# A change to a kernel

A Trainium2 kernel in raw Bass for eight cores. Each change is traced through the code before it is run; then its result is given, and at the end why.

## The inputs

From the reference program:

~~~python
D_MODEL = 1024
BATCH = 16
SEQ = 2048
DEPTH = 1
HEAD_DIM = 64
HEADS_PER_GROUP = 4
DILATION_GROUPS = ((128, 1), (512, 4), (2048, 16))
N_ATT_GROUPS = len(DILATION_GROUPS)
N_ATT_HEADS = N_ATT_GROUPS * HEADS_PER_GROUP
ATT_WIDTH = N_ATT_HEADS * HEAD_DIM
ATT_OUT_WIDTH = HEADS_PER_GROUP * HEAD_DIM
BLOCK = 128
POOL_WINDOWS = (2, 4, 8, 16)
N_POOL_GROUPS = len(POOL_WINDOWS)
POOL_WIDTH = D_MODEL
POOL_GROUP_WIDTH = POOL_WIDTH // N_POOL_GROUPS
IN_WIDTH = 3 * ATT_WIDTH + POOL_WIDTH + 2 * D_MODEL
D_FF = -(-8 * D_MODEL // (3 * 256)) * 256
N_ADA = 6
DEEPNORM_ALPHA = (2.0 * DEPTH) ** 0.25
DEEPNORM_BETA = (8.0 * DEPTH) ** -0.25
LN_EPS = 1e-5
kernel_name = "hybrid_dilated_attn_pool_deepnorm_adaln"
def setup_inputs(seed: int = 0) -> dict:
    key = jax.random.key(seed)
    ks = jax.random.split(key, 20)
    f32 = jnp.float32
    nrm = lambda k, shape, s: jax.random.normal(k, shape, f32) * s
    w_in = nrm(ks[3], (DEPTH, D_MODEL, IN_WIDTH), D_MODEL ** -0.5)
    w_in = w_in.at[:, :, 2 * ATT_WIDTH:3 * ATT_WIDTH].multiply(DEEPNORM_BETA)
    return {
        "x": nrm(ks[0], (BATCH, SEQ, D_MODEL), 1.0),
        "c": nrm(ks[1], (BATCH, D_MODEL), 1.0),
        "w_ada": nrm(ks[2], (DEPTH, D_MODEL, N_ADA * D_MODEL), 0.5 * D_MODEL ** -0.5),
        "b_ada": nrm(ks[4], (DEPTH, N_ADA * D_MODEL), 0.02),
        "w_in": w_in,
        "w_branch_att": nrm(ks[5], (DEPTH, ATT_OUT_WIDTH, D_MODEL), ATT_OUT_WIDTH ** -0.5),
        "w_pool_group": nrm(ks[6], (DEPTH, N_POOL_GROUPS, POOL_GROUP_WIDTH, POOL_GROUP_WIDTH), POOL_GROUP_WIDTH ** -0.5),
        "pool_scale": 1.0 + nrm(ks[7], (DEPTH, POOL_WIDTH), 0.1),
        "w_branch_pool": nrm(ks[8], (DEPTH, POOL_WIDTH, D_MODEL), POOL_WIDTH ** -0.5),
        "w_out": nrm(ks[9], (DEPTH, D_MODEL, D_MODEL), DEEPNORM_BETA * D_MODEL ** -0.5),
        "ln1_g": 1.0 + nrm(ks[10], (DEPTH, D_MODEL), 0.02),
        "ln1_b": nrm(ks[11], (DEPTH, D_MODEL), 0.02),
        "w_gate": nrm(ks[12], (DEPTH, D_MODEL, D_FF), D_MODEL ** -0.5),
        "w_up": nrm(ks[13], (DEPTH, D_MODEL, D_FF), D_MODEL ** -0.5),
        "w_down": nrm(ks[14], (DEPTH, D_FF, D_MODEL), DEEPNORM_BETA * D_FF ** -0.5),
        "ln2_g": 1.0 + nrm(ks[15], (DEPTH, D_MODEL), 0.02),
        "ln2_b": nrm(ks[16], (DEPTH, D_MODEL), 0.02),
    }
~~~

## The kernel

This version passes the check below. Parts that the changes do not touch are left out, as marked.

~~~python
import contextlib
import math
from collections import namedtuple
import numpy as np
import concourse.bass as bass
import concourse.mybir as mybir
from concourse.ap import AP
from concourse.bass_utils import run_bass_kernel_spmd
F32 = mybir.dt.float32
BF16 = mybir.dt.bfloat16
ALU = mybir.AluOpType
AF = mybir.ActivationFunctionType
P = 128
D = 1024
KC = 8
S = 2048
HALF = 1024
NB = 2
N_CORES = 8
DFF = 2816
NFC = 22
ALPHA = 2.0 ** 0.25
LN_EPS = 1e-5
DIL = (1, 4, 16)
NBLK = (16, 4, 1)
POOL_W = (2, 4, 8, 16)
NW = 6
FGROUPS = ((0, 6), (6, 14), (14, 22))
Turn = namedtuple("Turn", "bank full free extra taken")
Load = namedtuple("Load", "slot landed")
def alibi_slopes_np(n):
    def pow2(m):
        start = 2.0 ** (-8.0 / m)
        return [start ** (i + 1) for i in range(m)]
    if math.log2(n).is_integer():
        s = pow2(n)
    else:
        c = 2 ** math.floor(math.log2(n))
        s = pow2(c) + pow2(2 * c)[0::2][: n - c]
    return np.array(sorted(s, reverse=True), dtype=np.float32)
# ... lines 41 to 65 left out
def alternate(units, fills, per):
    out = []
    for u in units:
        out += u
        for _ in range(per):
            if fills:
                out += fills.pop(0)
    return out
def spread(fill, n):
    out = []
    done = 0
    for i in range(n):
        upto = (len(fill) * (i + 1) + n - 1) // n
        out.append(fill[done:upto])
        done = upto
    return out
class WorkOrder:
    def __init__(self):
        self.steps = []
        self.wide = []
        self.halved = []
        self.sums = []
        self.n_units = 0
        fills = []
        for b in range(NB):
            fills = self.sequence(b, fills)
        for f in fills:
            self.put(f)
    def put(self, steps):
        for s in steps:
            if s[0] == "feed":
                self.feed(*s[1:])
            elif s[0] == "paired":
                self.paired(*s[1:])
            elif s[0] == "visit_all":
                while self.wide:
                    self.visit(self.wide, 1)
                for queue in (self.halved, self.sums):
                    if queue:
                        self.visit(queue, len(queue))
            elif s[0] == "visit_to":
                while len(self.wide) > s[1]:
                    self.visit(self.wide, 1)
            else:
                self.steps.append(s)
    def unit(self):
        self.n_units += 1
        return (self.n_units - 1) % 7
    def feed(self, key, m, c0, w, halved):
        queue, step = self.halved if halved else self.wide, ("feed", key, m, c0, w, self.unit())
        self.steps.append(step)
        queue.append((step, halved, m == 0, m == KC - 1))
        if halved and len(queue) > 5:
            self.visit(queue, 3)
        while not halved and len(queue) > 2:
            self.visit(queue, 1)
    def paired(self, key, m, c0, w, halved):
        self.steps.append(("square", key, m, c0, w, self.unit()))
        if m % 2 == 0:
            self.even = self.steps[-1]
            while len(self.wide) > 1:
                self.visit(self.wide, 1)
            return
        queue, step = self.sums if halved else self.wide, ("pair", key, m // 2, c0, w, self.unit(), self.even, self.steps[-1])
        self.steps.append(step)
        queue.append((step, halved, m == 1, m == KC - 1))
        if halved and len(queue) > 2:
            self.visit(queue, 2)
    def visit(self, queue, n):
        self.steps.append(("stat", tuple(queue.pop(0) for _ in range(n))))
    def run(self, units, fills=None, per=1):
        self.put(alternate(units, fills or [], per))
    def qk_units(self, b, ph):
        return [[("qk", b, ph, tt, mc)] for tt in range(4) for mc in range(2)]
    def v_units(self, b, g):
        return [[("v", b, g, pr)] for pr in range(8)]
    def pool_units(self, b, hf, g):
        proj = [[("pp", b, hf, g, gi)] for gi in range(4)]
        band = [[("band", b, hf, g, cc, tq)] for cc in range(2) for tq in range(2)]
        return proj, band
    def sequence(self, b, fills):
# ... lines 147 to 167 left out
        for ph in range(5):
# ... lines 169 to 181 left out
            for i, f in enumerate(fill):
                merged.append(f)
                merged += extra[len(extra) * i // 8:len(extra) * (i + 1) // 8]
            dealt += spread(merged, 4)
        pj, bd = zip(*[self.pool_units(b, 0, g) for g in range(4)])
# ... lines 187 to 194 left out
        if b > 0:
            for i in range(2):
                late = spread(fills[4 * i:4 * i + 4] if i == 0 else fills[4:], len(dealt[i]))
                dealt[i] = [f for j, f_ in enumerate(dealt[i]) for f in [f_] + late[j]]
        self.attention(b, dealt + tail)
# ... lines 200 to 205 left out
    def pooled(self, pj, bd):
        out = [[u] for u in pj[0]]
        for g in range(1, 4):
            out += [[p, d] for p, d in zip(pj[g], bd[g - 1])]
        return out
# ... lines 211 to 234 left out
    def merge_units(self, b, hf):
        g = [[("gate", b, hf, m, tt)] for m in range(KC) for tt in range(2)]
        c = [[("close", b, hf, m, tt)] for m in range(KC) for tt in range(2)]
        return [g[0], g[1] + c[0] + c[1]] + [g[i] + c[i] for i in range(2, 16)]
    def mix_units(self, b, hf, tt):
        out = []
        for m in range(KC):
            u = [("wo", b, hf, tt, m)]
            if tt == 1 and m < 2:
                u.append(("visit_to", 1 - m))
            if tt == 1 and m == 1:
                u.append(("mom", (b, hf, 1, 0), 0, 512))
            out.append(u + [("paired" if tt == 0 else "feed", (b, hf, 1, tt), m, tt * 512, 512, tt == 1)])
        return out
    def norm1_units(self, b, hf, tt):
        key = (b, hf, 1, tt)
        cen = [("cen", key, m, tt * 512, 512, tt) for m in range(KC)]
        fin = [[("scl", key, m, tt * 512, 512, tt), ("h2", b, hf, m, tt)] for m in range(KC)]
        out = [[cen[0]]]
        for m in range(KC):
            if m + 1 < KC:
                out.append([cen[m + 1]])
            out.append(fin[m])
        return out
    def norm2_units(self, b, hf, part, c0, w, si, lead=1):
        key = (b, hf, 2, part)
        cen = [("cen", key, m, c0, w, si) for m in range(KC)]
        out = [[cen[m]] for m in range(lead - 1)]
        for m in range(KC + 1):
            one = []
            if m > 0:
                one.append(("out", key, m - 1, c0, w))
            if m + lead <= KC:
                one.append(cen[m + lead - 1])
            out.append(one)
            if m < KC:
                out.append([("scl", key, m, c0, w, si)])
        return out
    def early_x(self, b):
        out = []
        for m in range(0, KC, 2):
            out += [[("xearly", b, m)], [("xearly", b, m + 1)]]
            out += [[("hcv", b, m + i, tt)] for i in range(2) for tt in range(4)]
        return out
    def up_block(self, b, hf, tt, before):
        for kk in range(KC):
            self.put([s for f in before.get(kk, []) for s in f])
            if kk < KC - 2:
                self.put([("upk", b, hf, tt, kk)])
        self.put([("upend", b, hf, tt)] + [("up", b, hf, 0, fl, tt) for fl in range(3)])
    def half(self, b, hf, fills):
        last = b == NB - 1 and hf == 1
        mom = lambda nrm, part, si, w=512: ("mom", (b, hf, nrm, part), si, w)
        rstd = lambda nrm, part, si, w=512: ("rstd", (b, hf, nrm, part), si, w)
        if hf == 1:
            pj, bd = zip(*[self.pool_units(b, 1, g) for g in range(4)])
            self.run([f for u in self.pooled(pj, bd) for f in u] + bd[3], fills, 1)
        merge = self.merge_units(b, hf)
        while fills:
            self.put(merge.pop(0))
            for f in fills[:2]:
# ... lines 296 to 302 left out
        self.run(mix1[:3])
        self.put([rstd(1, 0, 0)])
        self.put(na.pop(0))
        self.run(mix1[3:8], na, 2)
        x1 = [[("x1", b, hf, m, tt)] for tt in range(2) for m in range(KC)]
        bg = []
        for fg, (f0, f1) in enumerate(FGROUPS[:-1] if last else FGROUPS):
            nf = f1 - f0
            if fg == 0:
                self.up_block(b, hf, 0, {3: na + [[("visit_all",)]], 5: [[mom(1, 1, 1)], [rstd(1, 1, 1)]]})
                self.run([[("up", b, hf, 0, 3 + i, 0)] for i in range(3)], nb_, 4)
                self.up_block(b, hf, 1, {3: nb_})
                bg = x1
                self.run([[("up", b, hf, 0, 3 + i, 1)] for i in range(3)], bg, 3)
                while len(bg) > 4:
                    self.put(bg.pop(0))
            else:
                self.run([[("up", b, hf, fg, fl + i, tt)] for fl in range(0, nf, 2) for tt in range(2) for i in range(2)], bg, 1)
            if fg < len(FGROUPS) - 1:
                self.run([[("down", b, hf, fg, 2 * m2 + mi, tt * 512, 512)]
                          for m2 in range(4) for mi in range(2) for tt in range(2)], bg, 1)
                if fg == 0 and hf == 1 and b + 1 < NB:
                    bg = self.early_x(b + 1)
                if fg == 0 and last:
                    bg = [[("late_w", q)] for i in range(4) for q in (i, 4 + i)]
            elif not last:
                while bg:
                    self.put(bg.pop(0))
                bg = self.norm2_units(b, hf, 0, 0, 512, 0)
                for tt in range(2):
                    for m in range(KC):
                        self.put([("down", b, hf, fg, m, tt * 512, 512), ("paired", (b, hf, 2, tt), m, tt * 512, 512, True)])
                        if tt == 1 and m == 2:
                            self.put([mom(2, 0, 0)])
                        if tt == 1 and m == 3:
                            self.put([rstd(2, 0, 0)])
                        if tt == 1 and m >= 5:
                            self.put(bg.pop(0))
        if last:
            return self.closing(b, hf, bg)
        return ([[]] * 4 + [[("visit_all",)], [mom(2, 1, 1)], [rstd(2, 1, 1)]] + bg
                + self.norm2_units(b, hf, 1, 512, 512, 1))
    def closing(self, b, hf, bg):
        fg = len(FGROUPS) - 1
        nf = FGROUPS[fg][1] - FGROUPS[fg][0]
        mom = lambda part, si, w: ("mom", (b, hf, 2, part), si, w)
        rstd = lambda part, si, w: ("rstd", (b, hf, 2, part), si, w)
        self.run([[("up", b, hf, fg, fl, 0)] for fl in range(nf)], bg, 1)
        while bg:
            self.put(bg.pop(0))
        for m in range(KC):
            self.put([("down", b, hf, fg, m, 0, 512), ("paired", (b, hf, 2, 0), m, 0, 512, True)])
        up = [[("up", b, hf, fg, fl, 1)] for fl in range(nf)]
        self.put(up[0] + up[1] + [("visit_all",), mom(0, 0, 512)])
        self.put(up[2] + [rstd(0, 0, 512)])
        bg = self.norm2_units(b, hf, 0, 0, 512, 0)
        self.run(up[3:], bg, 2)
        self.put([("lnset",)])
        down = lambda m, q: ("down", b, hf, fg, m, 512 + 256 * q, 256)
        fed = lambda m, q: ("feed", (b, hf, 2, 1 + q), m, 512 + 256 * q, 256, False)
        self.put([("downa", down(m, 0)) for m in range(3)])
        for m in range(KC):
            self.put([down(m, 0), fed(m, 0)])
            if bg:
                self.put(bg.pop(0))
        for m in range(KC):
            self.put([down(m, 1)])
            if m == 0:
                self.put([("visit_all",), mom(1, 1, 256)])
            self.put([fed(m, 1)])
            if m == 0:
                self.put([rstd(1, 1, 256)])
                bg = self.norm2_units(b, hf, 1, 512, 256, 1, 5)
            elif m > 1:
                for f in bg[:2]:
                    self.put(f)
                bg = bg[2:]
        self.put([("visit_all",), mom(2, 0, 256)])
        for f in bg[:3]:
            self.put(f)
        self.put([rstd(2, 0, 256)])
        return bg[3:] + self.norm2_units(b, hf, 2, 768, 256, 0, 5)
class Counts:
    def __init__(self, steps):
        self.steps = steps
        self.value = {}
        self.taker = {}
        self.before = {}
        self.bank = {}
        self.load = {}
        self.loads_behind = {}
        self.buffer_free = {}
        self.out_flag = {}
        self.begun = {s[1]: 6 for s in steps if s[0] == "downa"}
        self.gate_place = {}
        self.gate_before = {}
        self.total = {}
        self.place = {s: i for i, s in enumerate(steps)}
        self.count_flags()
        self.count_banks()
        self.count_loads()
    def up_by(self, flag, step, n=1):
        self.total[flag] = self.total.get(flag, 0) + n
        self.value[flag, step] = self.total[flag]
    def count_flags(self):
        swap = 0
        cen, scl, n_out = {}, {}, 0
        ups = []
        for s in self.steps:
            k = s[0]
            if k == "feed" and cast_by_pool(s):
                self.up_by("cast", s)
            if k == "hmod":
                self.up_by("h_act" if s[2] % 2 == 0 else "h_dve", s)
            elif k == "hcv":
                self.up_by("h_dve", s)
            elif k in ("scale1", "ex", "att", "close", "feed", "square", "h2", "x1", "foldprep"):
                self.up_by(k, s)
            elif k in ("rden", "pair", "keysum"):
                self.up_by(k, s, 2)
            elif k == "scale2":
                self.up_by("scale2", s, 6)
            elif k == "mom":
                self.before[s] = cen.get(s[2], 0)
                self.up_by("mean", s)
                self.up_by("msq", s)
            elif k == "rstd":
                self.before[s] = scl.get(s[2], 0)
                self.up_by("lnvar", s)
                self.up_by("rstd", s)
            elif k == "cen":
                self.up_by("cen", s)
                cen[s[5]] = self.value["cen", s]
            elif k == "scl":
                self.up_by("scl", s)
                scl[s[5]] = self.value["scl", s]
            elif k == "out":
                self.up_by("out", s)
                self.up_by(("do", n_out % 8), s, 16)
                self.out_flag[s] = n_out % 8
                n_out += 1
            elif k == "up":
                ups.append(s)
                self.gate_place[s] = len(ups) % 4
                same = len(ups) > 4 and ups[-5][1:3] == s[1:3]
                self.gate_before[s] = (ups[-5], 1) if same else (("close", s[1], s[2], KC - 1, 1), 0)
            if k == "pp" and s[2] == 0 and s[4] == 3:
                self.up_by("uh", s)
            if (k == "qk" and s[2] == 0) or (k == "v" and s[2] == 0) or k == "pp" or (k == "band" and (s[2] == 1 or s[3] < 2)):
                swap ^= 1
                self.taker[s] = "act" if swap else "dve"
# ... lines 454 to 458 left out
                self.taker[s] = "act" if s[2] < 2 and s[3] % 2 == 0 else "dve"
            if k == "band" and s[2] == 0 and s[5] == 0:
                self.taker[s] = "dve"
    def count_banks(self):
        one = {"mod": 1, "qk": 1, "v": 1, "sc": 2, "pv": 1, "fold": 1, "pp": 1, "band": 1, "gate": 3, "close": 1,
               "wo": 1, "down": 1, "up": 2}
        filled, taken, extra = [0] * 8, [0] * 8, [None] * 8
        held = [False] * 8
        at = 0
        def fill(name, takings, hold=False):
            nonlocal at
            while held[at]:
                at = (at + 1) % 8
            bk = at
            at = (at + 1) % 8
            held[bk] = hold
            filled[bk] += 1
            free = taken[bk]
            taken[bk] += takings
            self.bank[name] = Turn(bk, filled[bk], free, extra[bk], taken[bk])
            extra[bk] = None
            return bk
        moment = {}
        seen = {}
        for s in self.steps:
            if s[0] == "mom":
                moment[s[1]] = s
        for s in self.steps:
            k = s[0]
            if k == "upk" and s[4] == 0:
                for fl in range(3):
                    for j in range(2):
                        fill((("up", s[1], s[2], 0, fl, s[3]), j), 1)
            elif k == "downa":
                fill((s[1], 0), 1)
            elif k == "stat":
                for fed, halved, first, last in s[1]:
                    key = fed[1]
                    if first and halved:
                        bk = fill((key, 0), 1, True)
                        extra[bk] = ("mean", self.value["mean", moment[key]])
                    elif first:
                        bk = fill((key, 0), 0, True)
                        extra[bk] = ("msq", self.value["msq", moment[key]])
                        fill((key, 1), 1, True)
                    end = ("full", (key, 0 if halved else 1)) if last else None
                if end is None:
                    self.up_by("stat", s)
                    end = ("stat", s)
                for fed, _, _, _ in s[1]:
                    seen[fed[5]] = end
            elif k in ("feed", "square"):
                self.buffer_free[s] = seen.get(s[5])
            elif k == "pair":
                self.buffer_free[s] = seen.get(s[5])
                for sq in s[6:]:
                    seen[sq[5]] = ("pair", s)
            elif k == "rstd":
                held[self.bank[s[1], 0].bank] = False
                if (s[1], 1) in self.bank:
                    held[self.bank[s[1], 1].bank] = False
            elif k in one and (s, 0) not in self.bank:
                for j in range(one[k]):
                    fill((s, j), 1)
        self.banks_filled = filled
    def done(self, step):
        n = 0
        while (step, n + 1) in self.bank:
            n += 1
        return self.bank[step, n]
    @staticmethod
    def weights(s):
        k = s[0]
        if k == "mod":
            return [("ada", s[1])]
        if k == "qk":
            return [("qk", s[1], s[2])]
        if k == "v":
            return [("v", s[1], s[2])]
        if k == "pp":
            return [("pi", s[1], s[2], s[3])]
        if k == "fold":
# ... lines 541 to 543 left out
        if k == "wo":
            return [("wo", s[1], s[2], s[4] // 2)]
        if k == "up" and not (s[1] == NB - 1 and s[2] == 1 and s[3] == len(FGROUPS) - 1):
            return [(n, s[1], s[2], (FGROUPS[s[3]][0] + s[4]) // 2) for n in ("wg", "wu")]
        if k == "upk" and s[4] == 0:
# ... lines 549 to 554 left out
    def count_loads(self):
        wanted, until = [], {}
        for s in self.steps:
            for w in self.weights(s):
                if w not in until:
                    wanted.append(w)
                until[w] = s
# ... lines 562 to 564 left out
        for w in wanted:
            ends.setdefault(until[w], []).append(w)
        free, landed, held_by = list(range(NW)), [0] * NW, [None] * NW
        self.slot_after = {}
        nxt = 0
        def issue(place):
            nonlocal nxt
            while free and nxt < len(wanted):
                sl, w = free.pop(0), wanted[nxt]
                landed[sl] += 16
                self.load[w] = Load(sl, landed[sl])
                self.slot_after[w] = held_by[sl]
                held_by[sl] = w
                self.loads_behind.setdefault(place, []).append(w)
                nxt += 1
        issue(-1)
        for i, s in enumerate(self.steps):
            for w in ends.get(s, ()):
                free.append(self.load[w].slot)
            issue(i)
class Lane:
    def __init__(self, engine):
        self.engine = engine
        self.passed = {}
    def wait_ge(self, flag, value):
        if value > self.passed.get(flag.name, 0):
            self.engine.wait_ge(flag, value)
            self.passed[flag.name] = value
class Chip:
    def __init__(self, nc, es):
        self.nc = nc
        self.es = es
        self.dram()
        self.memory()
        self.flags()
    def sb(self, name, shape, dt):
        return self.es.enter_context(self.nc.sbuf_tensor(name, shape, dt))
    def flag(self, name):
        return self.es.enter_context(self.nc.semaphore(name))
    def dram(self):
        nc = self.nc
        def din(name, shape):
            return nc.dram_tensor(name, shape, F32, kind="ExternalInput").ap()
        self.xT = din("xT", [NB, D, S])
        self.cT = din("cT", [P, KC, NB])
        self.w_ada = din("w_ada", [24, P, KC, 256])
        self.b_adaT = din("b_adaT", [P, 48])
# ... lines 612 to 628 left out
        self.outT = nc.dram_tensor("outT", [NB, D, S], F32, kind="ExternalOutput").ap()
        self.wfold = nc.dram_tensor("wfold", [4, P, KC, 256], BF16, kind="Internal").ap()
    def memory(self):
# ... lines 632 to 661 left out
        self.st_t = sb("st_t", [P, 5, 512], F32)
# ... lines 663 to 666 left out
        self.psum = [self.es.enter_context(self.nc.psum_tensor(f"ps{i}", [P, 512], F32)) for i in range(8)]
    def flags(self):
# ... lines 669 to 695 left out
        self.merged_ready = f("merged_ready")
        self.fed = f("stat_fed")
        self.cast_ready = f("cast_ready")
        self.square_ready = f("square_ready")
        self.pair_ready = f("pair_ready")
        self.stat_seen = f("stat_seen")
        self.msq_ready = f("mean_square_ready")
        self.mean_ready = f("mean_ready")
        self.lnvar_ready = f("log_var_ready")
        self.rstd_ready = f("rstd_ready")
        self.cen_done = f("centred")
        self.scl_done = f("scaled")
        self.h2_ready = f("h2_ready")
        self.x1_done = f("x1_done")
        self.out_ready = f("out_ready")
    def part(self, t, width, off, dims, p0=0, n=P):
        return AP(t.tensor, t.offset + p0 * width + off, [[width, n]] + [list(d) for d in dims])
    def t1(self, off, dims):
        return self.part(self.T1[:], 8192, off, dims)
    def t2(self, off, dims, p0=0, n=P):
        return self.part(self.T2[:], 8192, off, dims, p0, n)
    def t3(self, off, dims):
        return self.part(self.T3[:], 8192, off, dims)
    def t3f(self, off, dims):
        return self.part(self.T3f, 4096, off, dims)
    def t4(self, off, dims):
        return self.part(self.T4[:], 4096, off, dims)
    def t4b(self, off, dims):
        return self.part(self.T4b, 8192, off, dims)
    def sg(self, off, n):
        return self.part(self.sg_t[:], 2048, off, [[1, n]])
    def ps(self, bk, off, dims, p0=0, n=P):
        return self.part(self.psum[bk][:], 512, off, dims, p0, n)
    def y(self, m, c0, w):
        return self.t1(m * 1024 + c0, [[1, w]])
    def h2(self, kk, tt):
        return self.t2(kk * 1024 + tt * 512, [[1, 512]])
    def act(self, fl, c0, w):
        return self.t4b(fl * 1024 + c0, [[1, w]])
    def w(self, slot, kk, c0, n):
        return self.wring[:, slot, kk * 256 + c0:kk * 256 + c0 + n]
    def w_late(self, q, kk, c0, n):
        return self.hT[:, q, kk * 256 + c0:kk * 256 + c0 + n]
    def probs(self, e, pr, rel, dims):
        if e == 0:
            return self.t3(4096 + (pr % 8) * 512 + rel, dims)
        return self.t4b(4096 + (pr % 8) * 512 + rel, dims)
    def keysum(self, e, pr, j, n):
        return self.part(self.t12b, 4096, e * 1024 + (pr % 4) * 256 + j * 128, [[1, 128 * n]])
    def stat_buf(self, buf, j, w):
        if buf < 3:
            return self.ybs_t[:, 2 * buf + j, 0:w]
        return self.t12b[:, buf - 3, 512 * j:512 * j + w]
    def stat_wide(self, buf):
        if buf < 3:
            return self.ybs_f[:, buf, :]
        return self.t12_t[:, buf - 3, :]
    def x_stage(self, tt, m):
        if tt < 2:
            return self.t1(tt * 4096 + m * 512, [[1, 512]])
        if tt == 2:
            return self.t4(m * 512, [[1, 512]])
        return self.sg_t[:, m, :] if m < 4 else self.t12_t[:, m - 4, :]
    def pool_map(self, ec, g, c0, n):
        return self.part(self.ybs_t[:], 3072, ec * 1024 + g * 256 + c0, [[1, n]])
def tok_slice(g, gb):
    d, nb = DIL[g], NBLK[g]
    r, n = gb // nb, gb % nb
    start = r + d * 128 * n
    return slice(start, start + d * 127 + 1, d)
def block_widths(g, pr):
    nb = NBLK[g]
    return [256 if ((2 * pr + j) % nb) < nb - 1 else 128 for j in range(2)]
def is_late(s):
    return s[1] == NB - 1 and s[2] == 1 and s[3] == len(FGROUPS) - 1
def cast_by_pool(s):
    return s[1][2] == 2
def is_block(s):
    return s[3] == 0 and s[4] < 3
def tensor_engine(nc, m, c, steps):
    pe = Lane(nc.tensor)
    def opened(name):
        t = c.bank[name]
        pe.wait_ge(m.taken[t.bank], t.free)
        if t.extra:
            pe.wait_ge({"mean": m.mean_ready, "msq": m.msq_ready}[t.extra[0]], t.extra[1])
        return t
    def landed(w):
        pe.wait_ge(m.w_landed[c.load[w].slot], c.load[w].landed)
        return c.load[w].slot
    def in_sbuf(name):
        t = c.bank[name]
        pe.wait_ge(m.taken[t.bank], t.taken)
    def h_ready(b, tt):
        if b == 0:
            pe.wait_ge(m.h_act, 4 * (tt + 1))
            pe.wait_ge(m.h_dve, 4 * (tt + 1))
        else:
            pe.wait_ge(m.h_dve, c.value["h_dve", ("hcv", b, KC - 1, tt)])
    def product(out, pairs):
        for i, (lhsT, rhs) in enumerate(pairs):
            ins = nc.tensor.matmul(out, lhsT, rhs, start=(i == 0), stop=(i == len(pairs) - 1))
        return ins
    for s in steps:
# ... lines 800 to 945 left out
        elif k == "stat":
            for fed, halved, first, last in s[1]:
                key, w, buf = fed[1], fed[4], fed[5]
                if fed[0] == "pair":
                    pe.wait_ge(m.pair_ready, c.value["pair", fed])
                else:
                    pe.wait_ge(m.fed, c.value["feed", fed])
                    if cast_by_pool(fed):
                        pe.wait_ge(m.cast_ready, c.value["cast", fed])
                ts = [c.bank[key, 0]] if halved else [c.bank[key, 0], c.bank[key, 1]]
                if first:
# ... lines 957 to 1003 left out
        elif k in ("down", "downa"):
# ... lines 1005 to 1019 left out
def scalar_engine(nc, m, c, steps):
    act = Lane(nc.scalar)
    def filled(name):
        t = c.bank[name]
        act.wait_ge(m.full[t.bank], t.full)
        return t
    def buffer_free(s):
        end = c.buffer_free[s]
        if end and end[0] == "stat":
            act.wait_ge(m.stat_seen, c.value["stat", end[1]])
        elif end and end[0] == "pair":
            act.wait_ge(m.pair_ready, c.value["pair", end[1]])
        elif end:
            act.wait_ge(m.full[c.bank[end[1]].bank], c.bank[end[1]].full)
    act.wait_ge(m.c0_landed, 32)
    nc.scalar.activation(m.scT_t[:], m.cT_t[:], AF.Silu).then_inc(m.cond_ready, 1)
    for s in steps:
# ... lines 1037 to 1047 left out
        elif k == "qk" and c.taker[s] == "act":
# ... lines 1049 to 1052 left out
            else:
                nc.scalar.copy(dst, src).then_inc(m.taken[t.bank], 1)
        elif k == "v" and c.taker[s] == "act":
            t = filled((s, 0))
            nc.scalar.copy(m.t3(s[3] * 512, [[1, 512]]), m.psum[t.bank][:, :]).then_inc(m.taken[t.bank], 1)
        elif k == "ex":
            _, b, ph, pr, e = s
# ... lines 1060 to 1067 left out
        elif k == "pv" and c.taker[s] == "act":
            _, b, ph, pr = s
            t = filled((s, 0))
            for n in (0, 2):
                if b > 0:
                    o = out_step(c, b - 1, 1, (ph % 2) * 4 + n + pr // 4, (256 * pr) % 1024)
                    act.wait_ge(m.out_landed[c.out_flag[o]], c.value[("do", c.out_flag[o]), o])
            nc.scalar.copy(m.t1((ph % 2) * 4096 + 256 * pr, [[2048, 2], [1, 256]]),
                           m.ps(t.bank, 0, [[256, 2], [1, 256]])).then_inc(m.taken[t.bank], 1)
        elif k == "rden":
# ... lines 1078 to 1085 left out
        elif k == "fold":
            _, m2, q = s
            t = filled((s, 0))
            if m2 >= 2:
                act.wait_ge(m.fold_landed[m2 % 2], 16)
            nc.scalar.copy(m.u_t[:, m2 % 2, 2 * q:2 * q + 2, :],
                           m.psum[t.bank][:, :].rearrange("p (a c) -> p a c", c=256)).then_inc(m.taken[t.bank], 1)
        elif k == "pp":
            _, b, hf, g, gi = s
            t = c.bank[s, 0]
            if c.taker[s] == "act":
                filled((s, 0))
                act.wait_ge(m.fold_landed[g % 2], 32)
                nc.scalar.copy(m.u_t[:, g % 2, 1 + 2 * gi:3 + 2 * gi, :],
                               m.psum[t.bank][:, :].rearrange("p (a c) -> p a c", c=256)).then_inc(m.taken[t.bank], 1)
            if hf == 0 and gi == 3:
                act.wait_ge(m.taken[t.bank], t.taken)
                nc.scalar.copy(m.uh_t[:, g, :], m.u_t[:, g % 2, 8, :]).then_inc(m.uh_ready, 1)
        elif k == "band" and c.taker[s] == "act":
            _, b, hf, g, cc, tq = s
# ... lines 1106 to 1108 left out
        elif k == "gate":
            _, b, hf, mo, tt = s
            si = 2 * tt
            if mo > 0:
                t = c.bank[("gate", b, hf, mo - 1, tt), 2]
# ... lines 1114 to 1117 left out
            t = filled((s, 0))
            nc.scalar.activation(m.sg_t[:, si, :], m.psum[t.bank][:, :], AF.Sigmoid).then_inc(m.taken[t.bank], 1)
            if mo > 0:
                t = c.bank[("close", b, hf, mo - 1, tt), 0]
                act.wait_ge(m.taken[t.bank], t.taken)
            t = filled((s, 1))
            nc.scalar.activation(m.sg_t[:, si + 1, :], m.psum[t.bank][:, :], AF.Sigmoid).then_inc(m.taken[t.bank], 1)
        elif k == "feed":
            _, key, mo, c0, w, buf = s
            t = c.bank[y_step(key, mo, c0, w), 0]
            act.wait_ge(m.taken[t.bank], t.taken)
            buffer_free(s)
            if not cast_by_pool(s):
                nc.scalar.copy(m.stat_buf(buf, 0, w), m.y(mo, c0, w))
            nc.scalar.activation(m.stat_buf(buf, 1, w), m.y(mo, c0, w), AF.Square).then_inc(m.fed, 1)
        elif k == "square":
            _, key, mo, c0, w, buf = s
            t = c.bank[y_step(key, mo, c0, w), 0]
            act.wait_ge(m.taken[t.bank], t.taken)
            buffer_free(s)
            nc.scalar.activation(m.stat_wide(buf), m.y(mo, c0, w), AF.Square).then_inc(m.square_ready, 1)
        elif k == "mom":
            _, key, si, w = s
            mean = 2 + 2 * si
            act.wait_ge(m.cen_done, c.before[s])
            act.wait_ge(m.rstd_ready, c.value["rstd", ("rstd",) + s[1:]] - 1)
            if (key, 1) in c.bank:
                filled((key, 1))
                t = filled((key, 0))
                nc.scalar.copy(m.st_t[:, mean, 0:w], m.psum[t.bank][:, 0:w]).then_inc(m.mean_ready, 1)
                nc.scalar.activation(m.st_t[:, 0, 0:w], m.psum[t.bank][:, 0:w], AF.Square).then_inc(m.msq_ready, 1)
            else:
                t = filled((key, 0))
                nc.scalar.activation(m.st_t[64:128, 0, :], m.psum[t.bank][0:64, :], AF.Square).then_inc(m.msq_ready, 1)
                nc.scalar.copy(m.st_t[0:64, mean, :], m.psum[t.bank][0:64, :])
                nc.scalar.copy(m.st_t[64:128, mean, :], m.psum[t.bank][0:64, :]).then_inc(m.mean_ready, 1)
        elif k == "rstd":
            _, key, si, w = s
            out = 1 + 2 * si
            wide = (key, 1) in c.bank
            t = c.bank[key, 1 if wide else 0]
            act.wait_ge(m.ones_ready, 3)
            act.wait_ge(m.taken[t.bank], t.taken)
            var = m.st_t[:, 0, 0:w] if wide else m.st_t[64:128, 0, :]
            eps = m.eps_t[:, 0:1] if wide else m.eps_t[64:128, 0:1]
            nc.scalar.activation(var, var, AF.Ln, bias=eps).then_inc(m.lnvar_ready, 1)
            act.wait_ge(m.lnvar_ready, c.value["lnvar", s])
            act.wait_ge(m.scl_done, c.before[s])
            if wide:
                nc.scalar.activation(m.st_t[:, out, 0:w], var, AF.Exp, scale=-0.5).then_inc(m.rstd_ready, 1)
            else:
                nc.scalar.activation(m.st_t[0:64, out, :], var, AF.Exp, scale=-0.5)
                nc.scalar.activation(m.st_t[64:128, out, :], var, AF.Exp, scale=-0.5).then_inc(m.rstd_ready, 1)
        elif k == "h2":
            _, b, hf, mo, tt = s
# ... lines 1173 to 1198 left out
def vector_engine(nc, m, c, steps):
    dve = Lane(nc.vector)
    def filled(name):
        t = c.bank[name]
        dve.wait_ge(m.full[t.bank], t.full)
        return t
    def in_sbuf(name):
        t = c.bank[name]
        dve.wait_ge(m.taken[t.bank], t.taken)
    nc.vector.memset(m.onesm[:], 1.0 / D).then_inc(m.ones_ready, 1)
    nc.vector.memset(m.ones_t[:], 1.0).then_inc(m.ones_ready, 1)
    nc.vector.memset(m.eps_t[:], LN_EPS / (ALPHA * ALPHA)).then_inc(m.ones_ready, 1)
    for s in steps:
        k = s[0]
        if k == "mod":
            t = filled((s, 0))
            j0 = 2 * s[1]
            dve.wait_ge(m.c0_landed, 32)
            nc.vector.tensor_tensor(
                m.modT[:, j0:j0 + 2, :], m.psum[t.bank][:, 0:4].rearrange("p (j b) -> p j b", b=NB),
                m.badaT_t[:, j0:j0 + 2].unsqueeze(2).broadcast_to([P, 2, NB]), ALU.add).then_inc(m.taken[t.bank], 1)
        elif k == "scale1":
            i = s[1]
            in_sbuf((("mod", 4 + i), 0))
            in_sbuf((("mod", i), 0))
            nc.vector.tensor_scalar(m.A1[:, 2 * i:2 * i + 2, :], m.modT[:, 8 + 2 * i:10 + 2 * i, :], 1.0, None,
                                    ALU.add).then_inc(m.scale1_ready, 1)
        elif k == "hmod" and s[2] % 2 == 1:
            _, tt, mo = s
            dve.wait_ge(m.x_landed[tt][mo // 4], 16)
            dve.wait_ge(m.scale1_ready, mo // 2 + 1)
            nc.vector.tensor_scalar(m.hT[:, mo, tt * 512:tt * 512 + 512], m.x_stage(tt, mo), m.A1[:, mo, 0:1],
                                    m.modT[:, mo, 0:1], ALU.mult, ALU.add).then_inc(m.h_dve, 1)
        elif k == "hcv":
# ... lines 1233 to 1235 left out
            dve.wait_ge(m.next_x_landed[q], 16 * (mo // 2 + 1))
            nc.vector.tensor_scalar(m.hT[:, mo, tt * 512:tt * 512 + 512], m.t3f(q * 2048 + tt * 512, [[1, 512]]),
                                    m.A1[:, mo, b:b + 1], m.modT[:, mo, b:b + 1], ALU.mult, ALU.add).then_inc(m.h_dve, 1)
        elif k == "qk" and c.taker[s] == "dve":
            t = filled((s, 0))
            src, dst = qk_places(m, s, t.bank)
            if s[4] == 0:
                nc.vector.tensor_scalar(dst, src, 0.125, None, ALU.mult).then_inc(m.taken[t.bank], 1)
            else:
                nc.vector.tensor_copy(dst, src).then_inc(m.taken[t.bank], 1)
        elif k == "v" and c.taker[s] == "dve":
            t = filled((s, 0))
            nc.vector.tensor_copy(m.t3(s[3] * 512, [[1, 512]]), m.psum[t.bank][:, :]).then_inc(m.taken[t.bank], 1)
        elif k == "sc":
            _, b, ph, pr = s
# ... lines 1251 to 1267 left out
        elif k == "pv" and c.taker[s] == "dve":
# ... lines 1269 to 1285 left out
            else:
                dst = m.t1(o + 2 * pr, [[2048, 2], [1, 2], [16, 128]])
                src = m.ps(t.bank, 0, [[256, 2], [128, 2], [1, 128]])
            nc.vector.tensor_tensor(dst, src, dst, ALU.add).then_inc(m.taken[t.bank], 1)
        elif k == "att":
            _, b, hp, q = s
            dve.wait_ge(m.rden_ready, c.value["rden", ("rden", b, hp, q)])
            in_sbuf((("pv", b, 4 + hp, 7), 0))
            nc.vector.tensor_tensor(
                m.attT[:, hp, q * 512:q * 512 + 512], m.t1(hp * 4096 + q * 512, [[1, 512]]),
                m.t1(hp * 4096 + 2048 + q * 512, [[1, 512]]), ALU.mult).then_inc(m.att_ready, 1)
        elif k == "foldprep":
            dve.wait_ge(m.pg_landed, 16)
            dve.wait_ge(m.c1_landed, 64)
            for ec in range(2):
                for g in range(4):
                    ins = nc.vector.tensor_scalar(m.pool_map(ec, g, 0, 256), m.sg(ec * 1024 + g * 256, 256),
                                                  m.prm[:, 4, 2 * g + ec:2 * g + ec + 1], None, ALU.mult)
            ins.then_inc(m.pg_ready, 1)
        elif k == "pp" and c.taker[s] == "dve":
# ... lines 1306 to 1308 left out
            for gg in (g - 2, g + 2):
                if 0 <= gg < 4 and (hf == 1 or gg < g):
                    dve.wait_ge(m.uh_ready, c.value["uh", ("pp", b, 0, gg, 3)])
            nc.vector.tensor_copy(m.u_t[:, g % 2, 1 + 2 * gi:3 + 2 * gi, :],
                                  m.psum[t.bank][:, :].rearrange("p (a c) -> p a c", c=256)).then_inc(m.taken[t.bank], 1)
        elif k == "band" and c.taker[s] == "dve":
# ... lines 1315 to 1317 left out
            if hf == 0 and tq == 0:
                dve.wait_ge(m.c1_landed, 64)
                nc.vector.tensor_scalar(m.t2(o + 16, [[1, 496]]), m.psum[t.bank][:, 16:512], 1.0 / POOL_W[g], None, ALU.mult)
                nc.vector.tensor_tensor(m.t2(o, [[1, 16]]), m.psum[t.bank][:, 0:16], m.corr_t[:, g, :],
                                        ALU.mult).then_inc(m.taken[t.bank], 1)
            else:
                nc.vector.tensor_scalar(m.t2(o, [[1, 512]]), m.psum[t.bank][:, :], 1.0 / POOL_W[g], None,
                                        ALU.mult).then_inc(m.taken[t.bank], 1)
        elif k == "scale2":
            for it in range(8, 24):
                in_sbuf((("mod", it), 0))
            dve.wait_ge(m.c1_landed, 64)
            v = nc.vector
            v.tensor_scalar(m.A2[:], m.modT[:, 32:40, :], 1.0, None, ALU.add).then_inc(m.scale2_ready, 1)
            dve.wait_ge(m.scale2_ready, 1)
            v.tensor_tensor(m.G2[:], m.A2[:], m.prm[:, 0, :].unsqueeze(2).broadcast_to([P, KC, NB]),
                            ALU.mult).then_inc(m.scale2_ready, 1)
            v.tensor_tensor(m.B2[:], m.A2[:], m.prm[:, 1, :].unsqueeze(2).broadcast_to([P, KC, NB]),
                            ALU.mult).then_inc(m.scale2_ready, 1)
            dve.wait_ge(m.scale2_ready, 3)
# ... lines 1338 to 1340 left out
        elif k == "gate":
# ... lines 1342 to 1346 left out
            t = filled((s, 2))
            nc.vector.tensor_tensor(m.t12_t[:, 2 * tt, :], m.psum[t.bank][:, :], m.sg_t[:, 2 * tt, :],
                                    ALU.mult).then_inc(m.taken[t.bank], 1)
        elif k == "close":
# ... lines 1351 to 1353 left out
            t = filled((s, 0))
            nc.vector.tensor_tensor(m.t12_t[:, 2 * tt + 1, :], m.psum[t.bank][:, :], m.sg_t[:, 2 * tt + 1, :],
                                    ALU.mult).then_inc(m.taken[t.bank], 1)
            in_sbuf((("gate",) + s[1:], 2))
            in_sbuf((s, 0))
            nc.vector.tensor_tensor(m.t3(mo * 1024 + tt * 512, [[1, 512]]), m.t12_t[:, 2 * tt, :],
                                    m.t12_t[:, 2 * tt + 1, :], ALU.add).then_inc(m.merged_ready, 1)
        elif k in ("wo", "down"):
            if k == "wo":
                _, b, hf, tt, mo = s
                gi, c0, w = 0, tt * 512, 512
                dve.wait_ge(m.xin_landed[mo], 16 * (2 * b + hf + 1))
            else:
                _, b, hf, fg, mo, c0, w = s
                gi = 1
                if fg == 0:
                    dve.wait_ge(m.x1_done, c.value["x1", ("x1", b, hf, mo, c0 // 512)])
                else:
                    in_sbuf((("down", b, hf, fg - 1, mo, c0 // 512 * 512, 512), 0))
            dve.wait_ge(m.scale2_ready, 6)
            t = filled((s, 0))
            nc.vector.scalar_tensor_tensor(m.y(mo, c0, w), m.psum[t.bank][:, 0:w], m.GA[:, gi, mo, b:b + 1], m.y(mo, c0, w),
                                           ALU.mult, ALU.add).then_inc(m.taken[t.bank], 1)
        elif k == "rstd":
            _, key, si, w = s
            wide = (key, 1) in c.bank
            dve.wait_ge(m.msq_ready, c.value["msq", ("mom",) + s[1:]])
            t = filled((key, 1 if wide else 0))
            var = m.st_t[:, 0, 0:w] if wide else m.st_t[64:128, 0, :]
            src = m.psum[t.bank][:, 0:w] if wide else m.psum[t.bank][64:128, :]
            nc.vector.tensor_tensor(var, src, var, ALU.subtract).then_inc(m.taken[t.bank], 1)
        elif k == "cen":
            _, key, mo, c0, w, si = s
            in_sbuf((y_step(key, mo, c0, w), 0))
            dve.wait_ge(m.mean_ready, c.value["mean", ("mom", key, si, w)])
            y = m.y(mo, c0, w)
            nc.vector.tensor_tensor(y, y, m.st_t[:, 2 + 2 * si, 0:w], ALU.subtract).then_inc(m.cen_done, 1)
        elif k == "scl":
            _, key, mo, c0, w, si = s
            dve.wait_ge(m.cen_done, c.value["cen", ("cen",) + s[1:]])
            dve.wait_ge(m.rstd_ready, c.value["rstd", ("rstd", key, si, w)])
            y = m.y(mo, c0, w)
            nc.vector.tensor_tensor(y, y, m.st_t[:, 1 + 2 * si, 0:w], ALU.mult).then_inc(m.scl_done, 1)
        elif k == "up":
            _, b, hf, fg, fl, tt = s
            t = c.bank[s, 0]
            dve.wait_ge(m.taken[t.bank], t.taken)
            t = filled((s, 1))
            nc.vector.tensor_tensor(m.act(fl, tt * 512, 512), m.psum[t.bank][:, :], m.sg_t[:, c.gate_place[s], :],
                                    ALU.mult).then_inc(m.taken[t.bank], 1)
def pool_engine(nc, m, c, steps):
    pool = Lane(nc.gpsimd)
    source = {"ada": m.w_ada, "qk": m.w_qk, "v": m.w_v, "pi": m.w_pi, "bp": m.w_bp, "ga": m.w_ga, "gb": m.w_gb,
              "fo": m.wfold, "wo": m.w_out, "wg": m.w_gate, "wu": m.w_up}
    def load(w):
        sl = c.load[w].slot
        if c.slot_after[w]:
            t = c.done(c.until[c.slot_after[w]])
            pool.wait_ge(m.full[t.bank], t.full)
        if w in (("qk", 0, 1), ("ada", 8)):
            for hh in range(2):
# ... lines 1415 to 1425 left out
    for i, s in enumerate(steps):
# ... lines 1427 to 1429 left out
        elif s[0] == "late_w":
            q = s[1]
            t = c.bank[("gate", NB - 1, 1, KC - 1, 1), 1]
            pool.wait_ge(m.full[t.bank], t.full)
            src = (m.w_gate, m.w_up)[q // 4][FGROUPS[-1][0] // 2 + q % 4]
# ... lines 1435 to 1481 left out
    sp.engine.dma_start(out=m.cT_t[:], in_=m.cT).then_inc(m.c0_landed, 16)
    sp.engine.dma_start(out=m.badaT_t[:], in_=m.b_adaT).then_inc(m.c0_landed, 16)
# ... lines 1484 to 1547 left out
def qk_places(m, s, bk):
    _, b, ph, tt, mc = s
    o = (ph % 2) * 4096 + mc * 2048
    if ph < 2:
        return m.psum[bk][:, :], m.t2(o + 512 * tt, [[1, 512]])
    if ph < 4:
        return m.ps(bk, 0, [[1, 4], [4, 128]]), m.t2(o + 128 * tt, [[512, 4], [1, 128]])
    return m.ps(bk, 0, [[1, 16], [16, 32]]), m.t2(o + 32 * tt, [[128, 16], [1, 32]])
def out_step(c, b, hf, mo, c0):
    for s in (("out", (b, hf, 2, 0), mo, 0, 512), ("out", (b, hf, 2, 1), mo, 512, 512)):
        if s[3] <= c0 < s[3] + s[4]:
            return s
    raise KeyError((b, hf, mo, c0))
def y_step(key, mo, c0, w):
    b, hf, nrm, part = key
    if nrm == 1:
        return ("wo", b, hf, part, mo)
    return ("down", b, hf, len(FGROUPS) - 1, mo, c0, w)
def last_up(b, hf):
    pb, ph = (b, 0) if hf else (b - 1, 1)
    fg = len(FGROUPS) - 1
    return ("up", pb, ph, fg, FGROUPS[fg][1] - FGROUPS[fg][0] - 1, 1)
def build_program():
    nc = bass.Bass("TRN2", target_bir_lowering=False)
    with contextlib.ExitStack() as es:
        m = Chip(nc, es)
        steps = WorkOrder().steps
        c = Counts(steps)
        sync_engine(nc, m, c, steps)
        pool_engine(nc, m, c, steps)
        tensor_engine(nc, m, c, steps)
        scalar_engine(nc, m, c, steps)
        vector_engine(nc, m, c, steps)
    return nc
_NC_CACHE = {}
def _get_nc():
    if 0 not in _NC_CACHE:
        _NC_CACHE[0] = build_program()
    return _NC_CACHE[0]
# ... lines 1587 to 1592 left out
    def blocks(w):
        n = w.shape[1] // 256
        return w.reshape(w.shape[0] // P, P, n, 256).transpose(2, 1, 0, 3)
# ... lines 1596 to 1622 left out
def kernel(**inputs):
    nc = _get_nc()
    in_maps = make_in_maps(inputs)
    res = run_bass_kernel_spmd(nc, in_maps, core_ids=list(range(N_CORES)))
    out = np.empty((NB * N_CORES, S, D), np.float32)
    for i in range(N_CORES):
        out[NB * i:NB * (i + 1)] = np.asarray(res.results[i]["outT"]).transpose(0, 2, 1)
    return out
~~~

## The check

Each version is built for the chip and then run in the instruction-level simulator with its race detector on. The run must end, and the outputs must be finite and agree with the reference within bounds. A version can fail by a data race, a semaphore race, a deadlock, NaN or inf, wrong values, a read of memory that it has not written, or a refusal by the build. The simulator fills memory that was never written with NaN and refuses most reads of bytes that still belong to an earlier tile.

## Change 1, to the kernel above

~~~diff
--- before.py
+++ after.py
@@ -117,7 +117,7 @@
         queue.append((step, halved, m == 0, m == KC - 1))
         if halved and len(queue) > 5:
             self.visit(queue, 3)
-        while not halved and len(queue) > 2:
+        while not halved and len(queue) > (3 if w == 256 else 2):
             self.visit(queue, 1)
     def paired(self, key, m, c0, w, halved):
         self.steps.append(("square", key, m, c0, w, self.unit()))
@@ -369,19 +369,28 @@
             self.put([down(m, 1)])
             if m == 0:
                 self.put([("visit_all",), mom(1, 1, 256)])
-            self.put([fed(m, 1)])
-            if m == 0:
-                self.put([rstd(1, 1, 256)])
-                bg = self.norm2_units(b, hf, 1, 512, 256, 1, 5)
-            elif m > 1:
+                bg = self.norm2_units(b, hf, 1, 512, 256, 1, 4)
                 for f in bg[:2]:
                     self.put(f)
-                bg = bg[2:]
+                self.put([rstd(1, 1, 256)])
+                for f in bg[2:4]:
+                    self.put(f)
+                bg = bg[4:]
+            self.put([fed(m, 1)])
+            if m == 1:
+                self.put([("free", (b, hf, 2, 1))])
+            if m > 0:
+                for f in bg[:3]:
+                    self.put(f)
+                bg = bg[3:]
+        for f in bg:
+            self.put(f)
         self.put([("visit_all",), mom(2, 0, 256)])
-        for f in bg[:3]:
+        bg = self.norm2_units(b, hf, 2, 768, 256, 0, 5)
+        for f in bg[:2]:
             self.put(f)
         self.put([rstd(2, 0, 256)])
-        return bg[3:] + self.norm2_units(b, hf, 2, 768, 256, 0, 5)
+        return bg[2:]
 class Counts:
     def __init__(self, steps):
         self.steps = steps
@@ -424,7 +433,8 @@
                 self.up_by("scale2", s, 6)
             elif k == "mom":
                 self.before[s] = cen.get(s[2], 0)
-                self.up_by("mean", s)
+                if not mean_in_bank(s[1]):
+                    self.up_by("mean", s)
                 self.up_by("msq", s)
             elif k == "rstd":
                 self.before[s] = scl.get(s[2], 0)
@@ -480,6 +490,7 @@
             return bk
         moment = {}
         seen = {}
+        kept = [s[1] for s in self.steps if s[0] == "free"]
         for s in self.steps:
             if s[0] == "mom":
                 moment[s[1]] = s
@@ -513,7 +524,7 @@
                 self.buffer_free[s] = seen.get(s[5])
                 for sq in s[6:]:
                     seen[sq[5]] = ("pair", s)
-            elif k == "rstd":
+            elif k == "free" or k == "rstd" and s[1] not in kept:
                 held[self.bank[s[1], 0].bank] = False
                 if (s[1], 1) in self.bank:
                     held[self.bank[s[1], 1].bank] = False
@@ -769,7 +780,9 @@
 def is_late(s):
     return s[1] == NB - 1 and s[2] == 1 and s[3] == len(FGROUPS) - 1
 def cast_by_pool(s):
-    return s[1][2] == 2
+    return s[1][2:] == (2, 1)
+def mean_in_bank(key):
+    return key == (NB - 1, 1, 2, 2)
 def is_block(s):
     return s[3] == 0 and s[4] < 3
 def tensor_engine(nc, m, c, steps):
@@ -1144,7 +1157,8 @@
             if (key, 1) in c.bank:
                 filled((key, 1))
                 t = filled((key, 0))
-                nc.scalar.copy(m.st_t[:, mean, 0:w], m.psum[t.bank][:, 0:w]).then_inc(m.mean_ready, 1)
+                if not mean_in_bank(key):
+                    nc.scalar.copy(m.st_t[:, mean, 0:w], m.psum[t.bank][:, 0:w]).then_inc(m.mean_ready, 1)
                 nc.scalar.activation(m.st_t[:, 0, 0:w], m.psum[t.bank][:, 0:w], AF.Square).then_inc(m.msq_ready, 1)
             else:
                 t = filled((key, 0))
@@ -1385,9 +1399,14 @@
         elif k == "cen":
             _, key, mo, c0, w, si = s
             in_sbuf((y_step(key, mo, c0, w), 0))
-            dve.wait_ge(m.mean_ready, c.value["mean", ("mom", key, si, w)])
             y = m.y(mo, c0, w)
-            nc.vector.tensor_tensor(y, y, m.st_t[:, 2 + 2 * si, 0:w], ALU.subtract).then_inc(m.cen_done, 1)
+            if mean_in_bank(key):
+                filled((key, 1))
+                mean = m.psum[filled((key, 0)).bank][:, 0:w]
+            else:
+                dve.wait_ge(m.mean_ready, c.value["mean", ("mom", key, si, w)])
+                mean = m.st_t[:, 2 + 2 * si, 0:w]
+            nc.vector.tensor_tensor(y, y, mean, ALU.subtract).then_inc(m.cen_done, 1)
         elif k == "scl":
             _, key, mo, c0, w, si = s
             dve.wait_ge(m.cen_done, c.value["cen", ("cen",) + s[1:]])
~~~

### Trace

1. The diff, hunk by hunk.
 - `feed`: the un-halved `wide` queue keeps 3 entries when `w == 256`, else 2.
 - `closing`: part 1 norm units use lead 4, some placed around `rstd(1, 1, 256)`. A new step `("free", key)` follows `fed(1, 1)`. All part 1 units come before `mom(2, 0, 256)`, and two part 2 units sit between that and `rstd(2, 0, 256)`.
 - `count_flags`: key (1,1,2,2) no longer counts `mean`.
 - `count_banks`: a key with a `free` step releases its banks there, not at `rstd`.
 - `cast_by_pool` narrows to keys ending (2, 1); `mean_in_bank` is new.
 - ScalarE `mom`: the mean copy to `st_t` is skipped for key (1,1,2,2).
 - VectorE `cen`: that key reads its mean from PSUM bank (key, 0) after two `filled` waits.

2. Does the longer queue overrun the seven statistics buffers? Feeds of width 256 occur only in `closing`. For part 1, `fed(3,0)` makes four entries and one is visited, and so on to m=7, leaving three. `visit_all` after `down(0,1)` drains those three. Part 2 repeats: first visit at `fed(3,1)`. At most four buffers are outstanding against `% 7`. A buffer's next feed has `seen[buf]` already set, and ScalarE waits in `buffer_free`. This closes.

3. Does the last stat still close the group? `m == KC - 1` sets `last`, and `end` becomes `("full", (key, 1))`. The feed and stat steps are in list order before `mom`, so TensorE waits only on earlier feeds. No cycle appears here.

4. The new unit lists. With lead 4 the list is cen0, cen1, cen2, [cen3], scl0, [out0,cen4], scl1, ... out7: 3 + 9 + 8 = 20 units. At m=0: cen0, cen1, rstd, cen2, cen3, leaving 16. Then m=1 to 5 take three each, and m=6 takes the last. Before that, key 0's 17 units lose 10 in `self.run(up[3:], bg, 2)` and 7 in the m loop, so overwriting `bg` loses nothing. Part 2 with lead 5 gives cen0, cen1 before rstd, the rest returned to the caller.

5. Can the new order of cen before rstd deadlock? VectorE's cen0 and cen1 of key 1 wait `mean_ready` from ScalarE's `mom(1)`, which waits bank fills of part 1. VectorE's rstd then waits `msq_ready`, and ScalarE's rstd waits `taken`. None of these waits on a later TensorE step: `down(1,1)` comes after. Order is acyclic.

6. The `free` step. `put` appends it in its final `else`. `count_banks` reads `s[1]`, the key, and clears both held bits. Between rstd(1) and the free, only `down(1,1)` fills a bank, and not one of the two held ones. Part 2's first stat comes at m=3, after the free, so at most two banks are held at a time. Reuse of bank (key 1, 0) waits `extra` = msq, raised by the Square after the mean copy; bank (key 1, 1) waits `taken` from VectorE's rstd. Both readers are covered. The printed engine branches test other kinds, so they ignore the step.

7. `cast_by_pool` for part 2 is now false. Who writes `stat_buf(buf, 0, w)`? ScalarE, by `nc.scalar.copy`, followed by the Square that increments `fed`. ScalarE is strict FIFO and the increment is on the later engine instruction; TensorE waits on `fed`. A buffer that GpSimd last wrote for part 1 was read by a stat that waited on `cast_ready`, and ScalarE waits on that stat before rewriting. GpSimd's own lines are left out; its count of casts and the TensorE wait use the same predicate. Key (b,hf,2,1) in other halves is `paired`, so it never reaches the predicate.

8. Missing `mean` values. `cen` looks up `mean` only in the `else` branch. `count_banks` looks it up only when `first and halved`; part 2 is un-halved and uses `msq`, still counted. No key error. Does a later fill overwrite the mean bank under VectorE? After part 2's stats no TensorE step remains in `closing`, and this is the last half, so the bank stays intact.

9. Operand legality of the new `cen`: one SBUF tensor, one PSUM tensor, fp32, width 256, SBUF output. The PSUM page of the Trainium skill allows at most one PSUM tensor input, and there is one.

10. Is y safe to overwrite? `cen` rewrites `y(mo, 768, 256)`, which ScalarE's feeds read. Bank (key, 1) full follows all stats, each of which waited on `fed`. This orders the overwrite after the reads.

11. Does anything order VectorE's read of the mean bank against ScalarE's? ScalarE `mom(2)` waits `cen_done` at `c.before[s]`, `rstd_ready` for the earlier rstd, then `filled((key, 1))`, `filled((key, 0))`, and runs `activation(m.st_t[:, 0, 0:w], m.psum[t.bank][:, 0:w], AF.Square)`. VectorE, after scl7 of key 1, reaches cen0: `in_sbuf`, `filled((key, 1))`, `filled((key, 0))`, then reads the same `psum[bank][:, 0:256]` on all 128 partitions. The removed wait was `mean_ready`; what kept VectorE off this bank was that the values came from `st_t`.

12. Could `c.before[s]` order them? It is `cen.get(0)`, the count at cen7 of key 0, passed long before. VectorE does not wait `msq_ready` until its rstd, which follows cen0 and cen1 in the list. So both engines are released by the same `full` increments, and cen0 and cen1 overlap the Square: nothing orders them. The Trainium skill's PSUM page says ScalarE and VectorE on the same bank and quadrant at once collide, reads against reads included, with wrong data returned. The old code had only ScalarE on bank (key, 0), and VectorE on bank (key, 1) after `msq_ready`.

13. Is there a similar clash later? cen2 onwards follow VectorE's rstd, which waits `msq_ready`, so ScalarE has left the bank. Only cen0 and cen1 are exposed. The halved `mom` reads partitions 0 to 63 while VectorE reads 64 to 127, which are different quadrants.

14. Weighing: queue length, hold, cast and count changes all close. The one open place is the unordered ScalarE and VectorE read of the mean bank in cen0 and cen1. It is two reads, so only a bank conflict check would report it, and that leaves real doubt. With both engines released by the same fill, the overlap is likely. The forecast is a data race in the form of a PSUM bank conflict.

Verdict before the run: it fails with a data race (chance of passing: 42 in 100).

### Result

The version failed with a data race.

~~~text
PsumBankConflict: PSUM bank conflict (core 0): DVE READ(ps0) and the earlier Activation READ(ps0) both use PSUM bank 0, partitions 0-31, and nothing orders them: the earlier instruction is Activation instruction #1266 and engine DVE is only synchronized with Activation instructions through #1265.
Prior Instruction I-17752 : ACT Activation out=[dt.float32@st_t_set:[[2560, 128], [1, 256]]] in=[dt.float32@ps0_set:[[512, 128], [1, 256]], 0, 1, 0] func=ActivationFunctionType.Square  update:S[mean_square_ready]++1
Current Instruction I-21344 : DVE TensorTensor out=[dt.float32@T1_set+768:[[8192, 128], [1, 256]]] in=[dt.float32@T1_set+768:[[8192, 128], [1, 256]], dt.float32@ps0_set:[[512, 128], [1, 256]]] op=AluOpType.subtract  update:S[centred]++1
~~~

## Trying a fix

Step 12 found it: Activation #1266 is the Square in `mom(2, 0, 256)`, and the DVE subtract, writing T1+768, is `cen` 0; both read ps0, with DVE ordered only through #1265. The new branch must wait for that Square's `msq_ready`, which keeps the mean in PSUM.

~~~diff
--- before.py
+++ after.py
@@ -1403,4 +1403,5 @@
             if mean_in_bank(key):
                 filled((key, 1))
+                dve.wait_ge(m.msq_ready, c.value["msq", ("mom", key, si, w)])
                 mean = m.psum[filled((key, 0)).bank][:, 0:w]
             else:
~~~

The Square carries the `msq_ready` increment, so its completion precedes every `cen` read of the bank. The value exists: `mom` still counts `msq`, and its key, 0 and 256 match `cen`. ScalarE's `mom` waits only for `cen` steps of part 0 and the `rstd` of part 1, all earlier in VectorE's order, so no cycle forms. No count changes. The remaining risk is a second fault hidden in the reordered tail or left-out lines, which looks small. Chance of passing: 88 in 100.

The patched version passed the check.

The run confirms that one wait on the Square orders these reads and that no second fault shows; the patched version was not run on a chip. The patch cures the fault, giving up only the overlap of the first two `cen` with the Square. The forecast's "waits only for" is too narrow: that `mom` also waits in `filled((key, 1))` and `filled((key, 0))`. No other printed place needs mending.

## Why change 1 failed

The rule is the Trainium skill's, on its PSUM page: two engines that access one bank and quadrant at the same time collide, reads included. Before the change, `cen` read `st_t` after `mean_ready`, and of this wide key's two banks VectorE read only (key, 1), after `msq_ready`.

A chip would be exposed too: by that page an overlap raises `PSUM_COLLISION`, and colliding reads mostly return wrong data. Whether these two overlap in time was not run.

The trace in hindsight. Step 12 decided it, and its finding that nothing orders the reads holds; that they do overlap in time was stated there without a measurement. `cen` 0 and 1 precede VectorE's `msq_ready` wait, and the `c.before[s]` bound is an old `cen` count. The message names `cen` 0; `cen` 1 was exposed likewise, as no wait on ScalarE's Square separates the two.

Step 3's "TensorE waits only on earlier feeds" is too narrow: a stat of part 1 also waits for `cast_ready`, which counts GpSimd's casts for earlier feeds, so its conclusion that no cycle appears is unaffected.

The result settles step 14's doubt whether two reads are reported. The patched version keeps the longer queue, the `free` step, the narrower `cast_by_pool`, the two `cen` before `rstd` and the mean in PSUM, and it passed, in line with steps 2, 5, 6, 7 and 8. Steps 6 and 7 rested partly on left-out engine lines: step 7 said so for GpSimd, and step 6 only by limiting itself to the printed branches.

To carry over. When a change gives an engine a new access to a PSUM bank, list every other engine's access to the same bank and 32-partition quadrant, reads too, and find what orders each pair. Look hardest where the change also drops a flag, as the replaced copy's was here. A shared `full` count orders both after the fill, not against each other.
